# A change to a kernel

A Trainium2 kernel in raw Bass. Each change is traced through the code before it is run; then its result is given, and at the end why.

## The inputs

From the reference program:

~~~python
D_MODEL = 2048
BATCH = 1
SEQ = 256
DEPTH = 1
EPS = 1e-6
N_BRANCH = 3
BRANCH_WIDTH = D_MODEL // 4
SGU_GROUPS = 8
SGU_GROUP_DIM = BRANCH_WIDTH // SGU_GROUPS
SGU_CHUNK = 128
MOBA_HEADS = 8
MOBA_HEAD_DIM = BRANCH_WIDTH // MOBA_HEADS
MOBA_BLOCK = 256
MOBA_TOPK = 3
MOBA_QBLOCK = 64
POOL_WINDOWS = (2, 4, 8, 16)
POOL_GROUPS = 4
POOL_GROUP_DIM = BRANCH_WIDTH // POOL_GROUPS
IN_SPLIT_POINTS = tuple(BRANCH_WIDTH * i for i in range(1, 7))
IN_WIDTH = 6 * BRANCH_WIDTH + N_BRANCH * D_MODEL
D_FF = 11 * D_MODEL // 4
CONV_WIDTH = 3
N_MOD = 6
_first_inputs = first_inputs
_narrow_inputs = first_inputs
N_META = 16
MLA_HEADS = 16
Q_LORA = 512
KV_LORA = 512
QK_NOPE = 128
QK_ROPE = 64
V_HEAD = 128
ROPE_THETA = 10000.0
Q_BLOCK = 128
SSM_WIDTH = 1024
SSM_GROUP = 16
SSM_GROUPS = SSM_WIDTH // SSM_GROUP
SSM_STATE = 64
DT_MIN = 1e-3
DT_MAX = 1e-1
N_BRANCH_2 = 2
D_FF_2 = -(-8 * D_MODEL // (3 * 256)) * 256
OFF_Q = Q_LORA
OFF_KV = OFF_Q + KV_LORA
def setup_inputs(seed=0):
    out = dict(first_inputs(seed))
    for name, value in second_inputs(seed + 1).items():
        if name != "x":
            out[name + "_2"] = value
    return out
def setup_inputs(seed=0):
    import zlib
    import numpy as np
    out = dict(_drawn_inputs(seed))
    spreads = {}
    factors = {'meta_tokens_2': 8.0,
     'norm_mix_2': 8.0,
     'w_in_2': 4.114,
     'norm_q_2': 8.0,
     'w_q_up_2': 8.0,
     'norm_kv_2': 8.0,
     'w_kv_up_2': 7.282,
     'w_attn_proj_2': 7.275,
     'ssm_lambda_re_2': 64.0,
     'ssm_lambda_im_2': 64.0,
     'ssm_log_step_2': 64.0,
     'ssm_b_re_2': 64.0,
     'ssm_b_im_2': 64.0,
     'ssm_c_re_2': 64.0,
     'ssm_c_im_2': 64.0,
     'ssm_d_2': 5.05,
     'w_glu_val_2': 4.436,
     'w_glu_gate_2': 8.0,
     'w_out_2': 3.797,
     'norm_ffn_2': 64.0,
     'norm_final_2': 7.662}
    for name, (base, spread) in spreads.items():
        noise = np.random.default_rng([zlib.crc32(name.encode()), seed]).standard_normal(out[name].shape)
        drawn = base * np.exp(spread * noise) if base else spread * noise
        out[name] = __import__('jax').numpy.asarray(drawn.astype(out[name].dtype))
    for name, factor in factors.items():
        out[name] = (out[name] * factor).astype(out[name].dtype)
    return out
~~~

## The kernel

This version passes the check below. Parts that the changes do not touch are left out, as marked.

~~~python
from contextlib import ExitStack, contextmanager
import numpy as np
import concourse.bass as bass
from concourse import mybir
F32 = mybir.dt.float32
F32R = mybir.dt.float32r
ALU = mybir.AluOpType
ACT = mybir.ActivationFunctionType
AX = mybir.AxisListType
P = 128
D = 2048
KD = D // P
S = 256
TT = S // P
META = 16
L = S + META
C = 512
GK = 4
# ... lines 19 to 25 left out
HEADS2, NOPE, ROPE = 16, 128, 64
SCALE1 = DH1 ** -0.5
SCALE2 = (NOPE + ROPE) ** -0.5
LAT = 512
SSM = 1024
KS = SSM // P
# ... lines 32 to 72 left out
    def add(self, n=1):
        self.k += n
@contextmanager
def engine_loop(eng, times, *tallies):
    with eng.Fori(0, times) as i:
        for t, per in tallies:
            t.base, t.k, t.i, t.per = t.base + t.k, 0, i, per
        yield i
        for t, per in tallies:
            assert t.k == per, [(a.k, b) for a, b in tallies]
    for t, per in tallies:
        t.base, t.k, t.i = t.base + per * times, 0, None
class Chain:
    def __init__(self, eng, sem):
        self.eng, self.sem, self.t = eng, sem, Tally()
# ... lines 88 to 91 left out
def block_program(nc, a, out):
    with ExitStack() as ctx:
# ... lines 94 to 100 left out
        def sem(name):
            if name not in sems:
                sems[name] = ctx.enter_context(nc.semaphore(name))
            return sems[name]
        raw = at("w_raw", [P, 4, GK, C], 0)
        whi = at("w_hi", [P, 2, GK, C], 32, F32R)
        wlo = at("w_lo", [P, 2, GK, C], 48, F32R)
# ... lines 108 to 116 left out
        rope = small("rope_tab", [P, 2, 3, 32])
# ... lines 118 to 126 left out
        rsum = small("row_sum", [P, 4])
        rinv = small("row_inv", [P, 4])
        ssmd = small("ssm_d", [P, KS])
        tril = small("tril", [P, P])
        U = 87.8125
        assert pos[0] <= U, pos
        def u(name, shape, kb, dt=F32):
            return at(name, shape, U + kb, dt)
# ... lines 135 to 178 left out
        qlT = [u("qlT_hi", [P, 4, S], 98, F32R), u("qlT_lo", [P, 4, S], 102, F32R)]
# ... lines 180 to 184 left out
        X0 = 64 - U
# ... lines 186 to 205 left out
        knat = u("local_nat", [P, P], 96.25)
        tmp1, tmp2 = u("pool_tmp1", [P, 320], 96.75), u("pool_tmp2", [P, 320], 30.375)
        eyek = u("eye_local", [P, P], 117.75)
# ... lines 209 to 223 stand in the diff
        mxT = [u("mxT_hi", [P, KD, S], 66, F32R), u("mxT_lo", [P, KD, S], 82, F32R)]
        m2 = u("m2", [P, TT, D], 98)
        rowM = u("rowM", [P, D], 48)
        junk2 = u("junk2", [P, D], 64)
        junk3 = u("junk3", [P, D], 32)
        fin = u("fin", [P, TT, D], 0)
        rowF = u("rowF", [P, D], 16)
        acc = [ctx.enter_context(nc.psum_tensor(f"acc{i}", [P, 2, C], F32)) for i in range(2)]
# ... lines 232 to 239 left out
        tp_full, tp_hi = sem("tp_full"), sem("tp_hi")
# ... lines 241 to 251 left out
        def _(sp):
            def load(slot, src):
                sp.dma_start(raw[:, slot].rearrange("p k c -> p (k c)"), src).then_inc(raw_in[slot], 16)
# ... lines 255 to 258 left out
            with sp.Fori(1, N_FRONT // 4) as i:
                for j in range(4):
                    sp.wait_ge(ada_used, (i - 1) * 4 + j + 1)
                    load(j, row(a["ada_stream"], i * 4 + j))
            for j in range(4):
                sp.wait_ge(ada_used, N_FRONT - 3 + j)
                load(j, a["w_stream"][j])
            def load_ada(dst, slot, src):
                sp.dma_start(dst[slot][:].rearrange("p k c -> p (k c)"), src).then_inc(ada_in[slot], 16)
            for j in range(2):
                load_ada(ada1, j, a["ada_stream"][N_FRONT + j])
            with sp.Fori(0, 3) as i:
                for s in range(16):
                    sp.wait_ge(lo_made, i * 16 + s + 1)
                    load(s % 4, row(a["w_stream"], i * 16 + s + 4))
                    if s % 4 < 3:
                        r = s // 4 * 3 + s % 4
                        sp.wait_ge(mod_used, i * 12 + r + 1)
                        load_ada(ada1, r % 2, row(a["ada_stream"], i * 12 + r + N_FRONT + 2))
            for s in range(16):
                sp.wait_ge(lo_made, 48 + s + 1)
                load(s % 4, a["w_stream"][48 + s + 4])
                r = 36 + s // 4 * 3 + s % 4
                if s % 4 < 3 and r + 2 < A_IN:
                    sp.wait_ge(mod_used, r + 1)
                    load_ada(ada1, r % 2, a["ada_stream"][N_FRONT + r + 2])
            with sp.Fori(0, 5) as i:
                for j in range(4):
                    sp.wait_ge(lo_made, i * 4 + j + 65)
                    load(j, row(a["w_stream"], i * 4 + j + 68))
            sp.wait_ge(pe_used, G_IN1 + G_MERGE)
            for j in range(2):
                load_ada(ada2, j, a["ada_stream"][N_FRONT + A_IN + j])
            for s in range(G_OUT1):
                g_ = G_IN1 + G_MERGE + s
                sp.wait_ge(lo_made, g_ + 1)
                load(s % 4, a["w_stream"][g_ + 4])
                if s + 2 < A_OUT:
                    sp.wait_ge(mod_used, A_IN + s + 1)
                    load_ada(ada2, s % 2, a["ada_stream"][N_FRONT + A_IN + s + 2])
            def stream(g0, g1):
                with sp.Fori(0, (g1 - g0) // 4) as i:
                    for j in range(4):
                        sp.wait_ge(lo_made, i * 4 + (g0 + j + 1))
                        load(j, row(a["w_stream"], i * 4 + (g0 + j + 4)))
            def one(g_):
                sp.wait_ge(lo_made, g_ + 1)
# ... lines 306 to 308 left out
            for s in range(8):
                one(g_lat + 8 + s)
                if s % 4 == 3:
                    n = s // 4
                    sp.wait_ge(sem("u_nat"), n + 1)
                    sp.dma_start(a["u_dram"][:, 4 * n:4 * n + 4], uT[:, 4 * n:4 * n + 4]).then_inc(sem("u_out"), 16)
            sp.wait_ge(sem("u_out"), 32)
            sp.wait_ge(sem("latT"), 1)
# ... lines 317 to 320 left out
            for n in range(8):
                for s in range(4):
                    one(g_lat + 16 + 4 * n + s)
                sp.wait_ge(sem("g_act"), n + 1)
                sp.dma_start(a["g_dram"][n], gst[n % 2][:]).then_inc(sem("g_saved"), 16)
            def local(j):
                sp.wait_ge(sem("k_nat"), j + 1)
                sp.dma_start(a["k_dram"][j], knat[:]).then_inc(sem("k_out"), 16)
                sp.wait_ge(sem("k_out"), 16 * (j + 1))
                if j >= 2:
                    sp.wait_ge(sem("y_full"), j - 1)
                for k in range(CH4):
                    s0 = CH4 - 1 - k
                    w = (CH4 - s0) * 32
                    sp.dma_start(ml[j % 2][k * 32:(k + 1) * 32, :, s0 * 32:P],
                                 a["k_dram"][j].rearrange("(q c) w -> c q w", q=4)[:, :, 0:w]).then_inc(sem("ml_in"), 16)
            gh = G_BEFORE_HEADS
            one(gh)
            one(gh + 1)
            local(0)
            for j in range(KS):
                one(gh + 2 + 2 * j)
                one(gh + 3 + 2 * j)
# ... lines 344 to 350 stand in the diff
                                 ys[t * 32:(t + 1) * 32].rearrange("p (j q) c -> p j q c", q=4)[:, :, q]).then_inc(sem("y_out"), 16)
            sp.wait_ge(sem("y_out"), 256)
            sp.dma_start(ysn[:], a["y_dram"]).then_inc(sem("y_in"), 16)
            one(gh + 18)
            one(gh + 19)
            stream(gh + 20, N_GROUPS - 4)
            for t in range(TT):
                sp.wait_ge(sem("fin"), t + 1)
                sp.dma_start(out[0, t * P:(t + 1) * P], fin[:, t]).then_inc(sem("out"), 16)
            sp.wait_ge(sem("out"), 16 * TT)
        @block.gpsimd
        def _(pool):
# ... lines 363 to 365 left out
            def fetch(name, dst, src):
                pool.dma_start(dst, src).then_inc(sem("ld_" + name), 16)
# ... lines 368 to 456 left out
            rsqrt_mean(LAT, [(P, 0, 2)])
            rsqrt_mean(LAT, [(P, 3, 5), (META, 5, 6)])
            fetch("mask2", mask2[:], a["mask2"])
            pool.wait_ge(sem("latT"), 1)
            fetch("ssm_w", braw[:, 0], a["ssm_b_re"])
            fetch("ssm_w", braw[:, 1], a["ssm_b_im"])
# ... lines 463 to 468 stand in the diff
            pool.wait_ge(sem("u_out"), 32)
            g.memset(bsrc[:], 0.0)
            g.memset(ml[0][:], 0.0)
# ... lines 472 to 547 left out
            def table(j):
# ... lines 549 to 565 left out
                if j >= 2:
                    pool.wait_ge(sem("y_full"), j - 1)
# ... lines 568 to 572 left out
                halves(c5[b], 1, 5, ALU.subtract)
# ... lines 574 to 577 left out
                pv = [Pt[:, r, tiles].unsqueeze(3).to_broadcast([P, 4, NA4, NB4]) for r in range(2)]
                qv = [Qt[:, r, tiles].unsqueeze(2).to_broadcast([P, 4, NA4, NB4]) for r in range(2)]
                cmul((w[:, 0], w[:, 1]), pv, qv, tmp1[:, 0:4 * NCH].rearrange("p (q a e) -> p q a e", q=4, e=NB4))
                chain(g.tensor_copy(mgt[b][:, :, 1:NCH], mag4[:, tiles].unsqueeze(2).to_broadcast([P, 4, NCH - 1])))
                pool.sem_inc(sem("w_made"), 1)
            for j in range(KS):
# ... lines 584 to 590 stand in the diff
                if n >= 2:
                    pool.wait_ge(sem("g_used"), n - 1)
                fetch(f"gate{n % 2}", gbuf[n % 2][:], a["g_dram"][n])
            pool.wait_ge(sem("mixT"), 1)
            fetch("rowM", rowM[:], bc(a["norm_ffn"]))
            rsqrt_mean(D, [(P, 0, 2)])
# ... lines 597 to 600 left out
        def _(act):
            chain = Chain(act, sem("act_chain"))
            m, rounds, his = Tally(), Tally(), Tally()
            sc = nc.scalar
            def split():
# ... lines 606 to 610 left out
                sc.activation(whi[:, s % 2], raw[:, s % 4], ACT.Copy).then_inc(hi_made, 1)
                m.add()
            def turn_hi(dst, w=2 * S):
                act.wait_ge(tp_full, rounds.n + 1)
                sc.activation(dst, tp[rounds.slot % 2][:, 0:w], ACT.Copy).then_inc(tp_hi, 1)
                rounds.add()
            def turns_hi(dst, n):
                for k in range(n // 2):
                    turn_hi(dst[:, 2 * k:2 * k + 2, :].rearrange("p a b -> p (a b)"))
# ... lines 620 to 626 left out
            sc.activation(cond[:], cond[:], ACT.Silu).then_inc(sem("cond"), 1)
# ... lines 628 to 633 left out
            def in1(cn, func):
# ... lines 635 to 638 left out
                if func:
                    v = pg[:, bass.ds(cn, 1)].rearrange("p a t c -> p (a t c)")
                    sc.activation(v, v, func).then_inc(sem("p_act"), 1)
# ... lines 642 to 655 left out
            for k in range(4):
                act.wait_ge(sem("pool_y"), k + 1)
                chain(sc.activation(yp[:, k], ms[k % 2][:, S:2 * S], ACT.Copy, scale=pscale[:, k:k + 1]))
                sc.activation(y3T[0][:, 2, k], yp[:, k], ACT.Copy).then_inc(sem("yp_hi"), 1)
            units = Tally()
            def exps(sct, w):
                act.wait_ge(sem("max"), units.n + 1)
                s, f = units.slot % 2, units.slot % 4
                sc.activation(sct[:, s, 0:w], sct[:, s, 0:w], ACT.Exp, bias=nmax[:, f:f + 1],
                              accum_out=rsum[:, f:f + 1]).then_inc(sem("exp"), 1)
# ... lines 666 to 700 left out
            def up1(c, last=False):
# ... lines 702 to 712 left out
                sc.activation(zc[:, 0:2], zc[:, 0:2], ACT.Gelu_apprx_tanh).then_inc(sem("z_gelu"), 1)
# ... lines 714 to 716 left out
                sc.activation(hid[0][:, bass.ds(c * 2, 2), :], zc[:, 0:2], ACT.Copy).then_inc(sem("hid_hi"), 1)
# ... lines 718 to 742 left out
            sc.activation(krwh[:], krw[:], ACT.Copy).then_inc(sem("krw_hi"), 1)
# ... lines 744 to 753 left out
            squares(lambda k: kvlat[:META, 2], lambda k: latsq[:META, :], META, (5,)).then_inc(sem("ssq"), 1)
# ... lines 755 to 762 left out
            sc.activation(scol[:, 7], scol[:, 7], ACT.Sin).then_inc(sem("trig"), 1)
            sc.activation(scol[:, 8], scol[:, 8], ACT.Sin).then_inc(sem("trig"), 1)
# ... lines 765 to 775 left out
            def turn_copy(parts):
                act.wait_ge(tp_full, rounds.n + 1)
                t = tp[rounds.slot % 2]
                for dst, np_, c0, c1 in parts:
                    ins = sc.activation(dst, t[:np_, c0:c1], ACT.Copy)
                ins.then_inc(tp_free[rounds.slot % 2], 1)
                rounds.add()
            def q_copy(j):
                act.wait_ge(sem("qn_full"), j + 1)
                sc.activation(qnT[j % 2][:].rearrange("p h s -> p (h s)"), acc[0][:, 0], ACT.Copy).then_inc(sem("qn"), 1)
            def k_copy(j):
                act.wait_ge(sem("kn_full"), j + 1)
                sc.activation(knT[j % 2][:], acc[1][:, :, 0:L], ACT.Copy).then_inc(sem("kn"), 1)
# ... lines 789 to 796 stand in the diff
            def p_copy(n):
                w = (n % 2 + 1) * P
                turn_copy([(pT2[:, n % 2, 0:w], P, 0, w), (pT2[:META, n % 2, 2 * P:3 * P], META, 2 * P, 3 * P)])
            def unit_exp(n):
                exps(sc2, META + (n % 2 + 1) * P)
            act.wait_ge(sem("g_saved"), 16 * 8)
            q_copy(0)
            k_copy(0)
            split()
# ... lines 806 to 816 stand in the diff
                p_copy(0)
                if more:
                    split()
                unit_exp(2)
# ... lines 821 to 846 stand in the diff
                split()
            glu = Tally()
            with engine_loop(act, 2, (m, 8), (glu, 2)) as i:
                for j in range(2):
                    for _ in range(2):
                        split()
                    act.wait_ge(pe_used, m.n - 2)
                    sc.activation(gtmp[:, j], bank(0)[:], ACT.Sigmoid).then_inc(sem("glu_sig"), 1)
                    for _ in range(2):
                        split()
                    glu.add()
            turns_hi(mxT[0], KD)
# ... lines 859 to 865 left out
            def up2(c):
# ... lines 867 to 873 left out
                sc.activation(hid[0][:, bass.ds(c * 2, 2), :], zc[:, 0:2], ACT.Copy).then_inc(sem("hid_hi"), 1)
# ... lines 875 to 885 left out
        def _(dve):
            chain = Chain(dve, sem("dve_chain"))
            m, chunks, rounds, los, norms = Tally(), Tally(), Tally(), Tally(), Tally()
            v = nc.vector
            def split():
                s = m.slot
                dve.wait_ge(hi_made, m.n + 1)
                v.tensor_tensor(wlo[:, s % 2], raw[:, s % 4], whi[:, s % 2].bitcast(F32), ALU.subtract).then_inc(lo_made, 1)
# ... lines 894 to 901 left out
            def turn_lo(lo, hi, w=2 * S):
                dve.wait_ge(tp_hi, los.n + 1)
                v.tensor_tensor(lo, tp[rounds.slot % 2][:, 0:w], hi.bitcast(F32), ALU.subtract).then_inc(tp_free[rounds.slot % 2], 1)
                los.add()
                rounds.add()
            def turns_lo(dst, n):
                for k in range(n // 2):
                    lo, hi = (d[:, 2 * k:2 * k + 2, :].rearrange("p a b -> p (a b)") for d in (dst[1], dst[0]))
                    turn_lo(lo, hi)
            def turn_copy(parts):
                dve.wait_ge(tp_full, rounds.n + 1)
                t = tp[rounds.slot % 2]
                for dst, np_, c0, c1 in parts:
                    ins = v.tensor_copy(dst, t[:np_, c0:c1])
                ins.then_inc(tp_free[rounds.slot % 2], 1)
                rounds.add()
            def turned():
                for b in range(2):
                    dve.wait_ge(tp_free[b], rounds.on_bank(b))
# ... lines 921 to 958 left out
            def in1(cn, turn, jj, with_ada):
# ... lines 960 to 965 left out
                dve.wait_ge(sem(f"ld_brow{jj % 2}"), (turn + 1) * 16)
# ... lines 967 to 974 left out
            def mod_bias(c0, c1, total):
                dve.wait_ge(mod_sum, total)
                v.tensor_tensor(mcol[:, c0:c1], mcol[:, c0:c1], ms[0][:, 0:c1 - c0], ALU.add).then_inc(sem("mod_cols"), 1)
# ... lines 978 to 1008 left out
            for k in range(4):
                dve.wait_ge(sem("yp_hi"), k + 1)
                v.tensor_tensor(y3T[1][:, 2, k], yp[:, k], y3T[0][:, 2, k].bitcast(F32), ALU.subtract).then_inc(sem("yp_lo"), 1)
# ... lines 1012 to 1025 left out
            outs = Tally()
            def unit_out(parts, dst, src):
                f = outs.slot % 4
                if parts:
                    turn_copy(parts)
                else:
                    dve.wait_ge(sem("exp"), outs.n + 1)
                chain(v.reciprocal(rinv[:, f:f + 1], rsum[:, f:f + 1]))
                dve.wait_ge(sem("pv"), outs.n + 1)
                v.tensor_scalar(dst, src, rinv[:, f:f + 1], None, ALU.mult).then_inc(sem("o_free"), 1)
                outs.add()
            slopes = [2.0 ** (-(8.0 / HEADS1) * (h + 1)) for h in range(HEADS1)]
            for hp in range(4):
                turn_copy([(qkT[:, hp % 2].rearrange("p a b -> p (a b)"), P, 0, C)])
                def unit(n):
                    h, qt = divmod(n, 2)
# ... lines 1042 to 1044 left out
                for n in range(4):
                    h, qt = divmod(n, 2)
# ... lines 1047 to 1083 left out
            dve.wait_ge(acc_free, chunks.n)
# ... lines 1085 to 1100 left out
            def up1(c, last=False):
# ... lines 1102 to 1122 left out
                v.tensor_tensor(lo, zc[:, 0:2], hi.bitcast(F32), ALU.subtract).then_inc(sem("hid_lo"), 1)
# ... lines 1124 to 1141 left out
            dve.wait_ge(acc_free, chunks.n)
# ... lines 1143 to 1151 left out
            v.tensor_tensor(krwl[:], krw[:], krwh[:].bitcast(F32), ALU.subtract).then_inc(sem("krw_lo"), 1)
# ... lines 1153 to 1156 left out
            def rotate(dst, src, cos, sin, tmp):
                x1, x2 = half_of(src, 0), half_of(src, 1)
                chain(v.tensor_tensor(tmp[0], x1, cos, ALU.mult))
                chain(v.tensor_tensor(tmp[1], x2, sin, ALU.mult))
                chain(v.tensor_tensor(tmp[2], x2, cos, ALU.mult))
                chain(v.tensor_tensor(tmp[3], x1, sin, ALU.mult))
                chain(v.tensor_tensor(half_of(dst, 0), tmp[0], tmp[1], ALU.subtract))
                chain(v.tensor_tensor(half_of(dst, 1), tmp[2], tmp[3], ALU.add))
# ... lines 1165 to 1168 left out
            v.tensor_copy(krT[0:ROPE, :], ms[1][0:ROPE, 0:L]).then_inc(sem("kr_copied"), 1)
            dve.wait_ge(tp_full, rounds.n + 1)
# ... lines 1171 to 1212 left out
            def exp(dst, z):
# ... lines 1214 to 1268 left out
            def scans(j):
                mg = mgt[j % 2][:].rearrange("p q c -> p (q c)")
                for r in range(2):
                    ins = v.tensor_tensor_scan(zz[:, r].rearrange("p q c -> p (q c)"), mg,
                                               vv[:, r].rearrange("p q c -> p (q c)"), 0.0, ALU.mult, ALU.add)
                chain(ins)
            def rotate_out(j):
                if j:
                    dve.wait_ge(sem("y_full"), j)
                cs_ = slice(MCH - 1, NCH - 1)
# ... lines 1279 to 1284 left out
                chain(tt(t1, zr, wi, ALU.mult))
                tt(xx[:, 0], xx[:, 0], t0, ALU.subtract)
                chain(tt(xx[:, 1], xx[:, 1], t1, ALU.add))
# ... lines 1288 to 1304 stand in the diff
                dve.sem_inc(tp_free[rounds.slot % 2], 1)
                dve.sem_inc(sem("k_nat"), 1)
                rounds.add(1)
# ... lines 1308 to 1354 stand in the diff
                    dve.wait_ge(sem("ys_hi"), 1)
                    v.tensor_tensor(ysT[1][:].rearrange("p j (c t) -> p j c t", t=CH4), ysn[:].rearrange("p j t c -> p j c t"),
                                    ysT[0][:].rearrange("p j (c t) -> p j c t", t=CH4).bitcast(F32),
                                    ALU.subtract).then_inc(sem("ys_lo"), 1)
# ... lines 1359 to 1386 left out
            dve.wait_ge(acc_free, chunks.n)
# ... lines 1388 to 1395 left out
            with engine_loop(dve, FC // 2, (m, 8), (chunks, 2), (up2, 2), (chain.t, 2)) as i:
                for j in range(2):
# ... lines 1398 to 1404 left out
                    v.tensor_tensor(lo, zc[:, 0:2], hi.bitcast(F32), ALU.subtract).then_inc(sem("hid_lo"), 1)
# ... lines 1406 to 1414 left out
            dve.wait_ge(acc_free, chunks.n)
# ... lines 1416 to 1420 left out
        def _(pe):
            m, chunks, rounds = Tally(), Tally(), Tally()
            mm, tr = nc.tensor.matmul, nc.tensor.transpose
            def begin_chunk():
                if not chunks.early(2):
                    pe.wait_ge(acc_free, chunks.n - 1)
                b = bank(chunks.slot)
                chunks.add()
                return b
            def begin_group():
                pe.wait_ge(lo_made, m.n + 1)
                return m.slot % 2
            def end_group(ins):
                ins.then_inc(pe_used, 1)
                m.add()
            def three(o, sh, sl, mh, ml, start, stop, share=False):
                mm(o, sl, mh, start=start, stop=False, skip_group_check=share)
                mm(o, sh, ml, start=False, stop=False, skip_group_check=share)
                return mm(o, sh, mh, start=False, stop=stop, skip_group_check=share)
            def rows_chunk(xT, tiles, groups, off=0, k0=0, meta=None, hidden=None):
                b = begin_chunk()
                k = 0
                kt = sum(groups)
                for n in groups:
                    s = begin_group()
                    if hidden and k + n == kt:
                        pe.wait_ge(sem("hid_lo"), hidden)
                    for t in range(tiles):
                        for q in range(n):
                            c0 = off + t * P
                            ins = three(b[:, t], xT[0][:, k0 + k + q, c0:c0 + P], xT[1][:, k0 + k + q, c0:c0 + P],
                                        whi[:, s, q], wlo[:, s, q], k + q == 0, k + q == kt - 1)
                    if meta is not None:
                        for q in range(n):
                            ins = three(meta[0:META, :], xT[0][:, k + q, 0:META], xT[1][:, k + q, 0:META],
# ... lines 1456 to 1461 stand in the diff
                    s = begin_group()
                    for f in range(4):
                        for q in range(GK):
                            k = g * GK + q
                            ins = three(b[:, f], whi[:, s, q, f * P:(f + 1) * P], wlo[:, s, q, f * P:(f + 1) * P],
                                        xT[0][:, k], xT[1][:, k], k == 0 and f % 2 == 0, k == KD - 1, True)
                    end_group(ins)
            def turn(blocks):
                if not rounds.early(2):
                    pe.wait_ge(tp_free[rounds.slot % 2], rounds.on_bank(rounds.slot % 2))
                t = tp[rounds.slot % 2]
                for src, c in blocks:
                    n = src.shape[0]
                    w = int(np.prod(src.shape[1:]))
                    ins = tr(t[0:w, c:c + n], src, ident[0:n, 0:n])
                ins.then_inc(tp_full, 1)
                rounds.add()
            def turns(src, n):
                for k in range(n // 2):
                    turn([(src[:, t, (2 * k + q) * P:(2 * k + q + 1) * P], q * S + t * P) for q in range(2) for t in range(TT)])
            def turned():
                for b in range(2):
                    pe.wait_ge(tp_free[b], rounds.on_bank(b))
# ... lines 1485 to 1538 left out
            for k in range(4):
# ... lines 1540 to 1545 left out
                mm(ms[k % 2][:, S:2 * S], poolw[:, k], pooledT[:, k], start=True, stop=True).then_inc(sem("pool_y"), 1)
            pe.wait_ge(sem("yp_hi"), 4)
            pe.wait_ge(acc_free, chunks.n)
            units, outs = Tally(), Tally()
            for hp in range(4):
                turn([(pg[:, 2 + w_, t, hp * P:(hp + 1) * P], (2 * w_ + t) * P) for w_ in range(2) for t in range(TT)])
                turned()
                def scores(n):
                    h, qt = divmod(n, 2)
                    r0 = h * DH1
# ... lines 1556 to 1558 left out
                    mm(bk[:, 0:(qt + 1) * P], qkT[r0:r0 + DH1, hp % 2, qt],
                       qkT[r0:r0 + DH1, hp % 2, 2:3 + qt], start=True, stop=True).then_inc(sem("sc_full"), 1)
                    units.add()
                scores(0)
                for n in range(4):
                    h, qt = divmod(n, 2)
# ... lines 1565 to 1567 left out
                    pe.wait_ge(sem("exp"), outs.n + 1)
                    turn([(sc1[:, s, q * P:(q + 1) * P], q * P) for q in range(qt + 1)])
                    turned()
                    if not outs.early(2):
                        pe.wait_ge(sem("o_free"), outs.n - 1)
# ... lines 1573 to 1575 left out
                    ins.then_inc(sem("pv"), 1)
                    outs.add()
            pe.wait_ge(sem("o_free"), 16)
# ... lines 1579 to 1634 left out
            pe.wait_ge(acc_free, chunks.n - 1)
# ... lines 1636 to 1646 left out
            turned()
            def copied(r):
                pe.wait_ge(tp_free[r % 2], r // 2 + 1)
            def q_nope(j):
                s = begin_group()
                if j:
                    pe.wait_ge(sem("vn"), j)
                for h in range(2):
                    for q in range(GK):
                        ins = three(acc[0][:, 0, h * S:(h + 1) * S], whi[:, s, q, h * P:(h + 1) * P], wlo[:, s, q, h * P:(h + 1) * P],
                                    qlT[0][:, q], qlT[1][:, q], q == 0, q == GK - 1)
                ins.then_inc(sem("qn_full"), 1)
# ... lines 1659 to 1670 stand in the diff
                if j:
                    pe.wait_ge(sem("s_rot"), j)
                for h in range(2):
                    for q in range(GK):
                        ins = three(acc[1][:, h, 0:L], whi[:, s, q, h * P:(h + 1) * P], wlo[:, s, q, h * P:(h + 1) * P],
                                    kvT[0][:, q], kvT[1][:, q], q == 0, q == GK - 1)
                ins.then_inc(sem("kn_full"), 1)
            def v_rows(j):
                s = m.slot % 2
                pe.wait_ge(sem("qn"), j + 1)
                for t in range(TT):
                    for q in range(GK):
                        c0 = META + t * P
                        ins = three(acc[0][:, 0, t * S:(t + 1) * S], kvT[0][:, q, c0:c0 + P], kvT[1][:, q, c0:c0 + P],
                                    whi[:, s, q, 2 * P:4 * P], wlo[:, s, q, 2 * P:4 * P], q == 0, q == GK - 1)
                ins.then_inc(sem("v_full"), 1)
# ... lines 1687 to 1692 stand in the diff
                end_group(ins)
            def b_turns(j):
                pe.wait_ge(sem("tab_made"), j + 1)
                for r in range(2):
                    turn([(bsrc[:, r, q], q * P) for q in range(4)])
                return rounds.n - 1
            def local(j):
                pe.wait_ge(tp_free[rounds.slot % 2], rounds.on_bank(rounds.slot % 2))
                k = tp[rounds.slot % 2]
                for q in range(4):
                    for r in range(2):
# ... lines 1704 to 1713 stand in the diff
                bk = ms[n % 2]
                u_ = 4 * j + n
# ... lines 1716 to 1721 stand in the diff
                mm(bk[:, 0:w], qrT[j % 2][h * ROPE:(h + 1) * ROPE, qt * P:(qt + 1) * P],
# ... lines 1723 to 1744 stand in the diff
                pe.wait_ge(sem("kn"), j + 1)
                for r_ in range(2):
                    for q in range(4):
                        ins = mm(acc[1][:, r_, q * NCH:(q + 1) * NCH], bpT[:, r_, q], U2[:, 4 * j + q], start=True, stop=True)
                ins.then_inc(sem("s_full"), 1)
            def outputs(j):
                pe.wait_ge(sem("ml_in"), 64 * (j + 1))
                pe.wait_ge(sem("xs"), j + 1)
                for q in range(4):
                    o = acc[0][:, 1, q * OCH:(q + 1) * OCH]
                    mm(o, ml[j % 2][:, q], U2[:, 4 * j + q, MCH:NCH], start=True, stop=False)
# ... lines 1756 to 1762 stand in the diff
            q_rope(0)
            k_nope(0)
            v_rows(0)
# ... lines 1766 to 1778 stand in the diff
                if more:
                    q_rope(j + 1)
                r0 = p_turn(j, 0)
# ... lines 1782 to 1819 stand in the diff
                    rows_chunk(ysT, TT, [4] * 2)
            pe.wait_ge(sem("mix2"), 1)
            turns(mix2, KD)
            turned()
            with engine_loop(pe, 2, (m, 8), (chunks, 2)) as i:
                for _ in range(2):
                    rows_chunk(mxT, TT, [4] * 4)
            pe.wait_ge(sem("m2"), 1)
            turns(m2, KD)
            turned()
            up()
            down(2 * FC)
def kernel(**inputs):
# ... lines 1833 to 1848 left out
    def pairs(a_, b_, w=256):
        k = a_.shape[0]
        return np.stack([a_.reshape(k, -1, w), b_.reshape(k, -1, w)], 2).reshape(k, -1)
# ... lines 1852 to 1854 left out
        return [lst[i:i + n] for i in range(0, len(lst), n)]
    def flat(ll):
        return [x_ for l_ in ll for x_ in l_]
# ... lines 1858 to 1864 stand in the diff
              + interleave(groups(g["w_sgu_out"]), groups(g["w_moba_out"]), groups(g["w_pool_out"]))
              + groups(g["w_out"])
              + groups(pairs(w_up[:, :FF], w_up[:, FF:]))
              + groups(g["w_down"], DOWN_TILES)
              + groups(w_in2[:, :2 * LAT]) + groups(w_in2[:, off_u:])
              + interleave(groups(wq), groups(wkv))
# ... lines 1871 to 1878 left out
    feed = {"w_stream": np.stack(stream), "ada_stream": np.stack(groups(w_ada))}
# ... lines 1880 to 1885 left out
        feed[name] = g[name]
# ... lines 1887 to 1903 left out
    one = np.float32
# ... lines 1905 to 1911 left out
    dq = (tok[None] - tok[:, None]).astype(one)
    feed["dist"] = np.where(dq <= 0, dq, NEG).astype(one).reshape(TT, P, S).transpose(1, 0, 2)
    feed["tril"] = np.tril(np.ones((P, P), one))
    pos = np.arange(L)
    m2 = np.where(pos[None] <= tok[:, None] + META, 0.0, NEG).astype(one)
    feed["mask2"] = m2.reshape(TT, P, L).transpose(1, 0, 2)
    half = ROPE // 2
    freqs = (one(10000.0) ** (-np.arange(half, dtype=one) / one(half))).astype(one)
    ang = pos.astype(one)[:, None] * freqs[None]
    tab = np.zeros((P, 2, 3, half), one)
    for r, fn in enumerate((np.cos, np.sin)):
# ... lines 1923 to 1928 stand in the diff
    aps = {k: nc.dram_tensor(k, v.shape, F32, kind="ExternalInput").ap() for k, v in feed.items()}
    aps["x_dram"] = nc.dram_tensor("x_dram", (P, TT, D), F32, kind="Internal").ap()
    aps["u_dram"] = nc.dram_tensor("u_dram", (P, KS, CH4, NCH), F32, kind="Internal").ap()
    aps["g_dram"] = nc.dram_tensor("g_dram", (8, P, TT, C), F32, kind="Internal").ap()
    aps["k_dram"] = nc.dram_tensor("k_dram", (KS, P, P), F32, kind="Internal").ap()
    aps["y_dram"] = nc.dram_tensor("y_dram", (P, KS, CH4, OCH), F32, kind="Internal").ap()
    aps["mod_dram"] = nc.dram_tensor("mod_dram", (NMOD - 2, D), F32, kind="Internal").ap()
    out = nc.dram_tensor("out", (1, S, D), F32, kind="ExternalOutput").ap()
    block_program(nc, aps, out)
    res = run_bass_kernel_spmd(nc, [feed], core_ids=[0])
    return res.results[0]["out"]
~~~

## The check

Each version is built for the chip and then run in the instruction-level simulator with its race detector on. The run must end, and the outputs must be finite and agree with the reference within bounds. A version can fail by a data race, a semaphore race, a deadlock, NaN or inf, wrong values, a read of memory that it has not written, or a refusal by the build. The simulator fills memory that was never written with NaN and refuses most reads of bytes that still belong to an earlier tile. The race detector takes semaphore waits and drains, with what follows from them, as order. Queue order serves between TensorE's matmuls and transposes, except in the row-tile case below; on another engine it does not order a compute instruction's write after an earlier compute instruction's read, whatever the distance. It also counts as data races, when nothing orders them, two engines on one PSUM bank and 32-partition quadrant, reads included; two matmuls from different row tiles of one tiling mode into one bank and quadrant; and two Pool instructions in which different Q7 cores both read or both write the same 16 partitions, the cores being counted from each operand's start partition. A wait on an engine's compute instruction covers its earlier compute instructions. Most reads of SBUF or PSUM bytes last written under another tensor's name are refused, padding included.

## Change 1, to the kernel above

~~~diff
--- before.py
+++ after.py
@@ -209,15 +209,15 @@
         ysn = u("ys_nat", [P, KS, CH4, OCH], 66)
         gbuf = [u(f"gate_back{j}", [P, TT, C], 74 + 4 * j) for j in range(2)]
         ysT = [u("ysT_hi", [P, KS, S], 32, F32R), u("ysT_lo", [P, KS, S], 40, F32R)]
-        att2 = u("att2", [P, TT, D], 32)
+        attf = u("att_cols", [P, KD, S], 32)
         qnT = [u("qnT0", [P, 2, S], 48), u("qnT1", [P, 2, S], 66)]
-        qrn = u("q_rope", [P, TT, 2, ROPE], 50)
+        qrt = u("q_rope_tmp", [P, S], 50)
         qrT = [u("qrT0", [P, S], 51), u("qrT1", [P, S], 68)]
         knT = [u("knT0", [P, 2, L], 52), u("knT1", [P, 2, L], 69)]
         vn2 = [u("v2_0", [P, 3, 2 * NOPE], 54.25), u("v2_1", [P, 3, 2 * NOPE], 71.25)]
         sc2 = u("scores2", [P, 2, L], 57.25)
         pT2 = u("probsT2", [P, 2, 3 * P], 59.5)
-        qrt = u("q_rope_tmp", [P, 4, 4, 32], 62.5)
+        ropeT = [u("rope_cos", [P, S], X0 + 14.75), u("rope_sin", [P, S], 118.25)]
         attT = [u("attT_hi", [P, KD, S], 98, F32R), u("attT_lo", [P, KD, S], 8, F32R)]
         mix2 = u("mix2", [P, TT, D], 48)
         gtmp = u("glu_tmp", [P, 2, TT, C], 24)
@@ -344,7 +344,7 @@
                 if j + 1 < KS:
                     local(j + 1)
             sp.wait_ge(sem("gelu"), 1)
-            sp.wait_ge(sem("att"), 1)
+            sp.wait_ge(sem("head_free"), 2 * KS)
             for t in range(CH4):
                 for q in range(4):
                     sp.dma_start(a["y_dram"][q * 32:(q + 1) * 32, :, t],
@@ -463,6 +463,8 @@
             fetch("ssm_w", cc[:, 0], a["ssm_c_re"])
             fetch("ssm_w", cc[:, 1], a["ssm_c_im"])
             fetch("eyek", eyek[:], a["eyek"])
+            for r in range(2):
+                fetch("ropeT", ropeT[r][:], a["rope_cols"][:, r])
             lr, li, mag, sn, cs = (scol[:, j] for j in (0, 1, 4, 7, 8))
             t5, t6, t9, t10, t11, mag4 = (scol[:, j] for j in (5, 6, 9, 10, 11, 3))
             tt, ts = g.tensor_tensor, g.tensor_scalar
@@ -584,7 +586,7 @@
                 table(j)
             pool.wait_ge(sem("xs"), KS)
             pool.wait_ge(sem("y_full"), KS)
-            pool.wait_ge(sem("att"), 1)
+            pool.wait_ge(sem("head_free"), 2 * KS)
             pool.wait_ge(sem("g_saved"), 16 * 8)
             fetch("xre", x[:], a["x_dram"])
             for n in range(8):
@@ -789,8 +791,6 @@
             def v_copy(j):
                 act.wait_ge(sem("v_full"), j + 1)
                 sc.activation(vn2[j % 2][:, 0:2], acc[0][:, 0].rearrange("p (t d) -> p t d", t=2), ACT.Copy).then_inc(sem("vn"), 1)
-            def qr_copy(j):
-                turn_copy([(qrT[j % 2][:], P, 0, S)])
             def b_copy():
                 for r in range(2):
                     turn_copy([(bpT[:, r].rearrange("p q c -> p (q c)"), P, 0, C)])
@@ -806,11 +806,18 @@
             v_copy(0)
             b_copy()
             rounds.add(1)
-            qr_copy(0)
             split()
+            def head_copy(e):
+                act.wait_ge(sem("head_out"), e + 1)
+                sc.activation(attf[:, e], acc[0][:, 1, 0:S], ACT.Copy).then_inc(sem("head_free"), 1)
+            def att_hi(p):
+                act.wait_ge(sem("head_free"), 4 * (p + 1))
+                sc.activation(attT[0][:, 4 * p:4 * p + 4], attf[:, 4 * p:4 * p + 4], ACT.Copy).then_inc(sem("att_hi"), 1)
             for j in range(KS):
                 more = j + 1 < KS
                 unit_exp(0)
+                if j:
+                    head_copy(2 * j - 1)
                 if more:
                     q_copy(j + 1)
                 unit_exp(1)
@@ -821,26 +828,30 @@
                 if more:
                     k_copy(j + 1)
                 p_copy(1)
+                unit_exp(3)
                 if more:
                     v_copy(j + 1)
-                unit_exp(3)
+                head_copy(2 * j)
                 p_copy(2)
                 if more:
                     b_copy()
                     rounds.add(1)
-                    qr_copy(j + 1)
                 act.wait_ge(sem("y_full"), j + 1)
                 sc.activation(ys[:, 4 * j:4 * j + 4].rearrange("p q c -> p (q c)"), acc[0][:, 1, 0:4 * OCH], ACT.Copy).then_inc(sem("y_cp"), 1)
                 p_copy(3)
                 if more:
                     split()
+                else:
+                    for p in range(3):
+                        att_hi(p)
+            head_copy(2 * KS - 1)
+            att_hi(3)
             act.wait_ge(sem("y_cp"), KS)
-            turns_hi(attT[0], KD)
             sc.activation(ys[:], ys[:], ACT.Gelu_apprx_tanh).then_inc(sem("gelu"), 1)
             for _ in range(8):
                 split()
             act.wait_ge(sem("y_in"), 16)
-            act.wait_ge(sem("att_turned"), 1)
+            act.wait_ge(sem("att_lo"), 4)
             sc.activation(ysT[0][:].rearrange("p j (c t) -> p j c t", t=CH4), ysn[:].rearrange("p j t c -> p j c t"),
                           ACT.Copy).then_inc(sem("ys_hi"), 1)
             for _ in range(8):
@@ -1288,17 +1299,14 @@
                 dve.sem_inc(sem("xs"), 1)
             def q_rotate(j):
                 dve.wait_ge(pe_used, G_BEFORE_HEADS + 2 * j + 1)
-                qsrc = acc[0][:, 1, 0:2 * P].rearrange("p (t h d) -> p t h d", t=2, d=ROPE)
-                cosb, sinb = (rope[:, r, 0:2].unsqueeze(2).to_broadcast([P, 2, 2, 32]) for r in range(2))
-                rotate(qrn[:], qsrc, cosb, sinb,
-                       [qrt[:, q].rearrange("p (t h) d -> p t h d", h=2) for q in range(4)])
-                dve.sem_inc(sem("q_rope"), 1)
+                v.tensor_tensor(qrt[:], acc[0][:, 1, S:2 * S], ropeT[1][:], ALU.mult)
+                chain(v.tensor_tensor(qrT[j % 2][:], acc[0][:, 1, 0:S], ropeT[0][:], ALU.mult))
+                v.tensor_tensor(qrT[j % 2][:], qrT[j % 2][:], qrt[:], ALU.add).then_inc(sem("q_rope"), 1)
             def meta_v(j):
                 dve.wait_ge(pe_used, G_BEFORE_HEADS + 2 * j + 2)
                 v.tensor_copy(vn2[j % 2][:META, 2], acc[0][:META, 1, 2 * P:4 * P]).then_inc(sem("vm"), 1)
             def local_nat(j):
-                dve.wait_ge(tp_full, rounds.n + 3)
-                rounds.add(2)
+                dve.wait_ge(tp_full, rounds.n + 1)
                 if j:
                     dve.wait_ge(sem("k_out"), 16 * j)
                 chain(v.scalar_tensor_tensor(knat[:], eyek[:], ssmd[:, j:j + 1], tp[rounds.slot % 2][:, 0:P], ALU.mult, ALU.add))
@@ -1308,47 +1316,48 @@
             def unit(n):
                 w = META + (n % 2 + 1) * P
                 softmax_in(sc2, w, SCALE2, mask2[:, n % 2, 0:w], None, ms[n % 2])
-            def head_out(j, n):
-                h, qt = divmod(n, 2)
-                unit_out(None, att2[:, qt, (2 * j + h) * P:(2 * j + h + 1) * P], acc[0][:, 1, 0:P])
+            def scale(j, n):
+                w, f = META + (n % 2 + 1) * P, n % 4
+                dve.wait_ge(sem("exp"), 16 + 4 * j + n + 1)
+                chain(v.reciprocal(rinv[:, f:f + 1], rsum[:, f:f + 1]))
+                v.tensor_scalar(sc2[:, n % 2, 0:w], sc2[:, n % 2, 0:w], rinv[:, f:f + 1], None, ALU.mult).then_inc(sem("p2_scaled"), 1)
+            dve.wait_ge(sem("ld_ropeT"), 32)
             q_rotate(0)
             split()
             meta_v(0)
+            rounds.add(2)
             local_nat(0)
-            rounds.add(1)
             split()
             for j in range(KS):
                 more = j + 1 < KS
                 unit(0)
                 rotate_in(j)
+                scale(j, 0)
                 unit(1)
-                scans(j)
                 if more:
                     q_rotate(j + 1)
+                scans(j)
+                scale(j, 1)
                 unit(2)
                 if more:
                     split()
                 rotate_out(j)
-                head_out(j, 0)
+                scale(j, 2)
                 unit(3)
-                head_out(j, 1)
+                rounds.add(3)
                 if more:
                     meta_v(j + 1)
-                rounds.add(3)
-                if more:
+                    rounds.add(2)
                     local_nat(j + 1)
-                    rounds.add(1)
-                head_out(j, 2)
-                head_out(j, 3)
+                scale(j, 3)
                 rounds.add(1)
                 if more:
                     split()
-            dve.sem_inc(sem("ssm_done"), 1)
-            dve.wait_ge(sem("o_free"), outs.n)
-            dve.sem_inc(sem("att"), 1)
-            turns_lo(attT, KD)
-            turned()
-            dve.sem_inc(sem("att_turned"), 1)
+            dve.wait_ge(sem("y_full"), KS)
+            for p in range(4):
+                dve.wait_ge(sem("att_hi"), p + 1)
+                k = slice(4 * p, 4 * p + 4)
+                v.tensor_tensor(attT[1][:, k], attf[:, k], attT[0][:, k].bitcast(F32), ALU.subtract).then_inc(sem("att_lo"), 1)
             for n in range(4):
                 b = finish()
                 if n == 1:
@@ -1456,6 +1465,14 @@
                                         whi[:, s, q], wlo[:, s, q], k + q == 0, k + q == kt - 1)
                     k += n
                     end_group(ins)
+            def rows_group(b, xT, g):
+                s = begin_group()
+                for t in range(TT):
+                    for q in range(GK):
+                        k = g * GK + q
+                        ins = three(b[:, t], xT[0][:, k, t * P:(t + 1) * P], xT[1][:, k, t * P:(t + 1) * P],
+                                    whi[:, s, q], wlo[:, s, q], k == 0, k == KD - 1)
+                end_group(ins)
             def cols_chunk(xT):
                 b = begin_chunk()[:].rearrange("p a (b s) -> p (a b) s", s=S)
                 for g in range(KD // GK):
@@ -1659,12 +1676,13 @@
             def q_rope(j):
                 s = m.slot % 2
                 if j:
-                    pe.wait_ge(sem("o_free"), OUT0 + 4 * (j - 1))
+                    pe.wait_ge(sem("head_free"), 2 * (j - 1))
                     pe.wait_ge(sem("y_cp"), j - 1)
-                for t in range(TT):
+                for r in range(2):
                     for q in range(GK):
-                        ins = three(acc[0][:, 1, t * P:(t + 1) * P], qlT[0][:, q, t * P:(t + 1) * P], qlT[1][:, q, t * P:(t + 1) * P],
-                                    whi[:, s, q, 2 * P:3 * P], wlo[:, s, q, 2 * P:3 * P], q == 0, q == GK - 1)
+                        c0 = (2 + r) * P
+                        ins = three(acc[0][:, 1, r * S:(r + 1) * S], whi[:, s, q, c0:c0 + P], wlo[:, s, q, c0:c0 + P],
+                                    qlT[0][:, q], qlT[1][:, q], q == 0, q == GK - 1)
                 end_group(ins)
             def k_nope(j):
                 s = begin_group()
@@ -1687,6 +1705,8 @@
             def v_meta(j):
                 s = m.slot % 2
                 pe.wait_ge(sem("q_rope"), j + 1)
+                if j:
+                    pe.wait_ge(sem("head_free"), 2 * j - 1)
                 for q in range(GK):
                     ins = three(acc[0][0:META, 1, 2 * P:4 * P], kvT[0][:, q, 0:META], kvT[1][:, q, 0:META],
                                 whi[:, s, q, 2 * P:4 * P], wlo[:, s, q, 2 * P:4 * P], q == 0, q == GK - 1)
@@ -1704,10 +1724,6 @@
                         ins = mm(k[q * 32:(q + 1) * 32, 0:P], bsrc[:, r, q, 0:32], c5[j % 2][:, r, q, 0:P], start=r == 0, stop=r == 1)
                 ins.then_inc(tp_full, 1)
                 rounds.add()
-            def q_turn(j):
-                pe.wait_ge(sem("q_rope"), j + 1)
-                turn([(qrn[:, t].rearrange("p a b -> p (a b)"), t * P) for t in range(TT)])
-                return rounds.n - 1
             def scores(j, n):
                 h, qt = divmod(n, 2)
                 w = META + (qt + 1) * P
@@ -1716,6 +1732,7 @@
                 if n == 0:
                     pe.wait_ge(sem("qn"), j + 1)
                     pe.wait_ge(sem("kn"), j + 1)
+                    pe.wait_ge(sem("q_rope"), j + 1)
                 if u_ >= 2:
                     pe.wait_ge(sem("max"), MAX0 + u_ - 1)
                 mm(bk[:, 0:w], qnT[j % 2][:, h, qt * P:(qt + 1) * P], knT[j % 2][:, h, 0:w], start=True, stop=False)
@@ -1723,22 +1740,22 @@
                    krT[h * ROPE:(h + 1) * ROPE, 0:w], start=False, stop=True).then_inc(sem("sc_full"), 1)
             def p_turn(j, n):
                 qt, s = n % 2, n % 2
-                pe.wait_ge(sem("exp"), MAX0 + 4 * j + n + 1)
+                pe.wait_ge(sem("p2_scaled"), 4 * j + n + 1)
                 turn([(sc2[:, s, META + q * P:META + (q + 1) * P], q * P) for q in range(qt + 1)]
                      + [(sc2[:, s, 0:META], 2 * P)])
                 return rounds.n - 1
-            def pv(j, n, r):
-                h, qt = divmod(n, 2)
-                s = n % 2
-                copied(r)
-                if n == 0:
+            def pv(j, h, r0, r1):
+                copied(r0)
+                copied(r1)
+                if h == 0:
                     pe.wait_ge(sem("vn"), j + 1)
                     pe.wait_ge(sem("vm"), j + 1)
-                o = acc[0][:, 1, 0:P]
-                for q in range(qt + 1):
-                    mm(o, pT2[:, s, q * P:(q + 1) * P], vn2[j % 2][:, q, h * P:(h + 1) * P], start=q == 0, stop=False)
-                mm(o, pT2[:META, s, 2 * P:3 * P], vn2[j % 2][:META, 2, h * P:(h + 1) * P],
-                   start=False, stop=True).then_inc(sem("pv"), 1)
+                d = slice(h * P, (h + 1) * P)
+                o = acc[0][:, 1, 0:S]
+                mm(o.rearrange("p (t s) -> p t s", t=2), vn2[j % 2][:, 0, d], pT2[:, :, 0:P], start=True, stop=False)
+                mm(o[:, P:S], vn2[j % 2][:, 1, d], pT2[:, 1, P:2 * P], start=False, stop=False)
+                mm(o.rearrange("p (t s) -> p t s", t=2), vn2[j % 2][:META, 2, d], pT2[:META, :, 2 * P:3 * P],
+                   start=False, stop=True).then_inc(sem("head_out"), 1)
             def states(j, r):
                 copied(r - 1)
                 copied(r)
@@ -1756,7 +1773,7 @@
                     for r_ in range(2):
                         ins = mm(o, c5[j % 2][:, r_, q, 32:160], xx[:, r_, q], start=False, stop=r_ == 1)
                 ins.then_inc(sem("y_full"), 1)
-            MAX0, OUT0 = 16, 16
+            MAX0 = 16
             pe.wait_ge(acc_free, chunks.n)
             pe.wait_ge(sem("u_in"), 256)
             q_nope(0)
@@ -1766,13 +1783,14 @@
             v_meta(0)
             rb = b_turns(0)
             local(0)
-            rq = q_turn(0)
             pe.wait_ge(sem("vm"), 1)
             for j in range(KS):
                 more = j + 1 < KS
-                copied(rq)
                 scores(j, 0)
                 states(j, rb)
+                if j:
+                    pe.wait_ge(sem("y_cp"), j)
+                    pv(j - 1, 1, r2, r3)
                 if more:
                     q_nope(j + 1)
                 scores(j, 1)
@@ -1782,38 +1800,31 @@
                 scores(j, 2)
                 if more:
                     k_nope(j + 1)
-                if more:
-                    pe.wait_ge(sem("q_rope"), j + 2)
-                else:
-                    pe.wait_ge(sem("o_free"), OUT0 + 4 * j)
-                    pe.wait_ge(sem("y_cp"), j)
-                pv(j, 0, r0)
                 r1 = p_turn(j, 1)
                 scores(j, 3)
                 if more:
                     v_rows(j + 1)
-                pe.wait_ge(sem("o_free"), OUT0 + 4 * j + 1)
-                pv(j, 1, r1)
+                    pe.wait_ge(sem("q_rope"), j + 2)
+                else:
+                    pe.wait_ge(sem("head_free"), 2 * j)
+                pv(j, 0, r0, r1)
                 r2 = p_turn(j, 2)
-                pe.wait_ge(sem("o_free"), OUT0 + 4 * j + 2)
                 if more:
                     v_meta(j + 1)
                     rb = b_turns(j + 1)
                     local(j + 1)
-                    rq = q_turn(j + 1)
                     pe.wait_ge(sem("vm"), j + 2)
-                pv(j, 2, r2)
-                pe.wait_ge(sem("o_free"), OUT0 + 4 * j + 3)
+                pe.wait_ge(sem("head_free"), 2 * j + 1)
                 outputs(j)
                 r3 = p_turn(j, 3)
-                pe.wait_ge(sem("y_cp"), j + 1)
-                pv(j, 3, r3)
-            pe.wait_ge(sem("att"), 1)
-            turns(att2, KD)
-            turned()
-            with engine_loop(pe, 2, (m, 8), (chunks, 2)) as i:
-                for _ in range(2):
-                    rows_chunk(attT, TT, [4] * 4)
+            pe.wait_ge(sem("y_cp"), KS)
+            pv(KS - 1, 1, r2, r3)
+            for n in range(4):
+                b = begin_chunk()
+                for g in range(4):
+                    if n == 0:
+                        pe.wait_ge(sem("att_lo"), g + 1)
+                    rows_group(b, attT, g)
             pe.wait_ge(sem("ys_lo"), 1)
             with engine_loop(pe, 2, (m, 8), (chunks, 4)) as i:
                 for _ in range(4):
@@ -1858,7 +1869,7 @@
     w_up, w_in2 = g["w_up"], g["w_in_2"]
     wq = g["w_q_up_2"].reshape(LAT, HEADS2 // 2, 2, NOPE + ROPE)
     wq = np.concatenate([wq[..., :NOPE].reshape(LAT, HEADS2 // 2, -1), wq[..., NOPE:].reshape(LAT, HEADS2 // 2, -1),
-                         np.zeros((LAT, HEADS2 // 2, P), wq.dtype)], -1).reshape(LAT, -1)
+                         np.roll(wq[..., NOPE:], ROPE // 2, -1).reshape(LAT, HEADS2 // 2, -1)], -1).reshape(LAT, -1)
     wkv = g["w_kv_up_2"].reshape(LAT, HEADS2 // 2, 2, 2, NOPE).transpose(0, 1, 3, 2, 4).reshape(LAT, -1)
     off_kr, off_u = 2 * LAT, 2 * LAT + ROPE
     stream = (groups(g["w_in"])
@@ -1923,6 +1934,9 @@
         v = fn(ang.astype(np.float64)).astype(one)
         tab[:, r, 0], tab[:, r, 1], tab[:META, r, 2] = v[META:META + P], v[META + P:], v[:META]
     feed["rope"] = tab
+    angT = ang[META:].T.astype(np.float64)
+    feed["rope_cols"] = np.stack([np.tile(np.cos(angT), (4, 1)),
+                                  np.tile(np.concatenate([-np.sin(angT), np.sin(angT)]), (2, 1))], 1).astype(one)
     feed["eyek"] = np.concatenate([np.tile(np.eye(32, dtype=one), (4, 1)), np.zeros((P, P - 32), one)], 1)
     nc = bacc.Bacc("TRN2", target_bir_lowering=False, num_devices=1)
     feed = {k: np.ascontiguousarray(v) for k, v in feed.items()}
~~~

### Trace

1. Hunks in diff order.
   - Buffers: `attf` [P,16,256] at 32 replaces `att2`. `qrt` becomes [P,256] at 50. `ropeT` goes to absolute 78.75 KB and U+118.25.
   - SP and Pool: the `att` waits become `head_free >= 16`. Pool adds two fetches on `ld_ropeT`.
   - ScalarE: `qr_copy` goes. `head_copy`, `att_hi` come, and `exp(3)` moves before `v_copy`.
   - VectorE: `q_rotate` is three ops. `scale` replaces `head_out`. `att_lo` replaces `turns_lo`, and the `rounds` adds move.
   - TensorE: `rows_group` is new. `q_rope` writes two 256-column halves. `v_meta` gains a wait. `q_turn` goes. `pv` handles a head. The attention projection loop is opened up.
   - Host: rolled rope weights fill the former zero columns, and `rope_cols` is added.

2. Does the rope arithmetic hold? `np.roll(..., 32, -1)` on 64 columns puts x2 in rows 0..31 and x1 in rows 32..63. The sine table is -sin, then +sin. The result is x1·cos - x2·sin and x2·cos + x1·sin. `angT` is [32,256]; tiling gives [128,256] and stacking gives [128,2,256], which matches `a["rope_cols"][:, r]`. Output partitions are h*64+d, as `scores` slices `qrT`. The values close.

3. Are the tables present when first read? Two DMAs of +16 make 32, and `dve.wait_ge(sem("ld_ropeT"), 32)` is the full total. By the Trainium skill's DMA page only the full count means all data landed, and this wait asks for it. Sin occupies absolute 206.0625 to 207.0625 KB, starting exactly where `eyek` ends, below 208. Other occupants of those ranges stand in left-out lines. Pool's later `x` fetch follows `head_free` 16, after `q_rotate(7)`.

4. Is `qrt` safe across trips? The first multiply writes it, `chain` on the second covers both, and the add reads it. The next write, in `q_rotate(j+1)`, follows a `sc_full` wait in `unit`. TensorE's `scores(j,0)` waited `q_rope >= j+1`, so the old read is done.

5. Do the transpose rounds agree? Initially TensorE turns b, b, local. VectorE does `rounds.add(2)` then `local_nat`; ScalarE does `b_copy` then one add. Per middle trip TensorE makes p0, p1, p2, b, b, local, p3: seven. VectorE counts 3+2+1+1=7; ScalarE 3+2+1+1=7. At j=7 each counts four. Closed.

6. Can `scale` or `pT2` meet stale data? `scale(j,n)` waits exp 16+4j+n+1, chains the reciprocal, then increments `p2_scaled` to 4j+n+1, the value `p_turn` awaits. `p_copy(2)` overwrites slot 0 only after turn 2, issued after `pv(j,0)` and so after its matmuls. In `pv`, key tile 0 serves both query tiles, tile 1 only columns P:S, and META both. Every slice read was written by `p_copy`.

7. Who shares `acc[0][:,1]` in the loop? Take j=3.
   - `pv(2,1)` waits `y_cp` 3 and raises `head_out` to 6.
   - `head_copy(5)` raises `head_free` to 6. `q_rope(4)` waits `head_free` 2*(4-1)=6 and `y_cp` 3.
   - `pv(3,0)` waits `q_rope` 5, so VectorE has read both halves.
   - `v_meta(4)` waits `head_free` 7, and `outputs(3)` waits `vm` 5 and `head_free` 7.
   - j=0 skips the old-head parts. At j=7 `pv(7,0)` waits `head_free` 14.
   All ordered inside the loop.

8. Could the new order deadlock? At j=3 ScalarE runs exp0, `head_copy(5)`, `q_copy(4)`, exp1, p0, exp2, `k_copy(4)`, p1, exp3, `v_copy(4)`, `head_copy(6)`. TensorE offers scores0, `pv(2,1)`, `q_nope(4)`, scores1, `q_rope(4)`, turn0, scores2, `k_nope(4)`, turn1, scores3, `v_rows(4)`, `pv(3,0)`. VectorE's `q_rotate(4)` needs `q_rope(4)`, issued before turn0. `scale(3)` follows `local_nat(4)`, whose matmuls precede turn3. No cycle shows.

9. Now the tail. ScalarE at j=7 runs `for p in range(3): att_hi(p)`, and only afterwards `head_copy(2 * KS - 1)` and `att_hi(3)`. TensorE runs `pv(KS - 1, 1, r2, r3)`, then `b = begin_chunk()`, and for n=0, g=0 only `pe.wait_ge(sem("att_lo"), 1)`. Then `rows_group` writes `b[:, 0]` and `b[:, 1]`. Which accumulator is `b`?

10. The GLU part settles the slot. The first two groups must be split before `q_copy(0)` and `k_copy(0)`, and the printed head code makes 2+14=16 splits for 16 head groups, so ScalarE is two groups ahead. `whi` has two slots, so it cannot lead further. With X the first GLU group, after the 16 attention splits and two more, `m.n` is X+4. The wait `pe_used >= m.n - 2` is X+2: the first GLU chunk is done, and ScalarE reads it at `bank(0)`. Four attention chunks precede it, so the first attention chunk has the same parity: slot 0. `acc[0]` is that pair of banks.

11. Does anything order `head_copy(15)`'s read of `acc[0][:, 1, 0:S]` before TensorE's `b[:, 1]` matmul?
   - `begin_chunk` waits `acc_free >= chunks.n - 1`, already met before the heads.
   - `begin_group` waits `lo_made` for the first attention group, split in trip j=6.
   - `y_cp >= 8` precedes `pv(7,1)`, so it cannot cover a copy waiting for `head_out` 16.
   - `att_lo` 1 comes from VectorE after `att_hi` 1 and `y_full` 8. `att_hi(0)` needs `head_free` 4 and stands before `head_copy(15)` in ScalarE's stream.
   Nothing covers the copy. Only g=3, with `att_lo` 4, follows `att_hi(3)` and `head_free` 16, but g=0 has already written bank 1 with `start=True`, across 512 columns.

12. Is it a fault if the copy usually finishes during the t=0 matmuls? The Trainium skill's PSUM page says TensorE write against a ScalarE read in one bank and quadrant must be semaphore-guarded and raises a collision when overlapping. Issue timing is no guard, and the detector counts the unordered pair on every schedule.

13. Other tail overlaps: `attT[0]` at 98 covers `qlT`, whose last TensorE reads precede `head_out`. `attT[1]` waits `y_full` 8. `ysT` over `attf` is held by `att_lo` 4 and then `ys_hi`. `ysn` over `vn2[1]` is held by `head_free` 16. These close.

14. The loop body and arithmetic appear sound. The one fault is certain in ordering terms: the first attention projection group writes `acc[0][:, 1]` with no order after the last head copy. The forecast is a data race report on that PSUM bank; wrong values in head 15 would be only a possible consequence.

Verdict before the run: it fails with a data race (chance of passing: 6 in 100).

### Result

The version failed with a data race.

~~~text
PsumBankConflict: PSUM bank conflict (core 0): Activation READ(acc0) and the earlier PE WRITE(acc0) both use PSUM bank 1, partitions 0-31, and nothing orders them: the earlier instruction is PE instruction #10978 and engine Activation is only synchronized with PE instructions through #10960.
Prior Instruction I-12584 :  PE Matmult out=[dt.float32@acc0_set+512:[[1024, 128], [1, 512]]] in=[dt.float32r@w_hi_50_set+512:[[4096, 128], [1, 512]], dt.float32r@attT_hi_188_set+384:[[4096, 128], [1, 128]]] start_tensor_calc=False stop_tensor_calc=False tile_size=(128, 128) tile_position=(0, 0) 
Current Instruction I-3320 : ACT Activation wait:S[head_out]>=16 out=[dt.float32@att_cols_174_set+3840:[[4096, 128], [1, 256]]] in=[dt.float32@acc0_set+512:[[1024, 128], [1, 256]], 0, 1, 0] func=ActivationFunctionType.Copy  update:S[head_free]++1
~~~

## Trying a fix

Step 11 found it: PE #10978 is `rows_group`'s `b[:, 1]` matmul (`acc0_set+512`, `attT_hi`), while Activation waiting `head_out` >= 16 is `head_copy(15)`, ordered only through PE #10960. TensorE needs `head_free` 16 before the chunk; `att_lo` 1 cannot supply it.

~~~diff
--- before.py
+++ after.py
@@ -1820,4 +1820,5 @@
             pe.wait_ge(sem("y_cp"), KS)
             pv(KS - 1, 1, r2, r3)
+            pe.wait_ge(sem("head_free"), 2 * KS)
             for n in range(4):
                 b = begin_chunk()
~~~

`head_free` reaches 16 only when `head_copy(15)` has completed, so both halves of `acc[0]` are free before `rows_group` starts. That copy needs only `head_out` 16, raised by the preceding `pv`, and the three `att_hi` before it need at most `head_free` 12, so no cycle arises. The remaining risk is a hidden fault in the later tail, such as a left-out use of `ssm_done` or a buffer overlap; the printed reuse looks ordered. Chance of passing: 86 in 100.

The patched version passed the check.

The run confirms the ordering and the forecast; the patched version was not run on a chip. The wait cures the fault and keeps the change. It orders slightly more than the fault needs: the try's "before the chunk" is too early, since the t=0 matmuls write `acc[0][:, 0]`, and only those on `b[:, 1]` need `head_free` 16. The overlap of those 12 matmuls with the last copy is given up.

## Why change 1 failed

The check's text decides it: accesses of two engines to one PSUM bank and quadrant must be ordered. Before the change VectorE was the last reader of the heads, and `pe.wait_ge(sem("att"), 1)` ordered the projection after it; the change made ScalarE the reader and removed that wait. A chip is exposed too: the Trainium skill's PSUM page reports a collision error and wrong reads when such accesses overlap, and an earlier `start=True` write would replace the head's output. Whether a given run overlaps depends on timing.

The trace in hindsight. The trace's forecast was right. Steps 9 to 11 decided it and hold: the slot was worked out as `acc[0]`, then each wait ahead of the t=1 matmuls was tested.

Recounted: 2+14=16 splits, seven transpose rounds per middle trip, and `head_free` 6, 7, 14 and 16 all agree.

Step 10 inferred the slot through the GLU read, since the earlier chunk count is left out; the message's tensor name settles it. Step 4's `sc_full` wait rests on left-out lines of `softmax_in`, and steps 3 and 13 on occupants not printed.

The patched version passed, which settles the doubts of steps 3 to 8 and 13, and the forecast's doubt about `ssm_done`, for the simulator only.

To carry over. When a change replaces one "all done" semaphore by staged ones, check that each reuse of a buffer or PSUM bank is ordered after its last reader. A stage signal raised by an instruction ahead of that reader on the same engine does not cover it.
